# A change to a kernel

A Trainium2 kernel in Tile. Each change is traced through the code before it is run; then its result is given, and at the end why.

## The inputs

From the reference program:

~~~python
D_MODEL = 1024
BATCH = 1
SEQ = 1024
DEPTH = 2
GRID_W = 64
CTX_LEN = 256
EPS = 1e-6
N_MOD = 6
RET_HEADS = 4
RET_DK = 128
RET_DV = 128
RET_CHUNK = 128
ROPE_BASE = 10000.0
FNET_GROUPS = 4
FNET_CH = 128
DN_HEADS = 4
DN_DK = 128
DN_DV = 128
DN_CHUNK = 64
DN_CONV = 3
SGU_GROUPS = 4
SGU_CH = 128
SGU_CHUNK = 128
MOE_GROUPS = 4
MOE_EXP_PER_GROUP = 8
MOE_EXPERTS = MOE_GROUPS * MOE_EXP_PER_GROUP
MOE_TOP_K = 2
MOE_HIDDEN = 512
MOE_BLOCK = 128
RET_QK = RET_HEADS * RET_DK
RET_V = RET_HEADS * RET_DV
FNET_W = FNET_GROUPS * FNET_CH
E_K = RET_QK
E_V = 2 * RET_QK
E_G = 2 * RET_QK + RET_V
E_F = 2 * RET_QK + 2 * RET_V
EVEN_IN = E_F + FNET_W
EVEN_MIX = RET_V + FNET_W
DN_QK = DN_HEADS * DN_DK
DN_V = DN_HEADS * DN_DV
SGU_W = SGU_GROUPS * SGU_CH
O_K = DN_QK
O_V = 2 * DN_QK
O_Z = 2 * DN_QK + DN_V
O_A = O_Z + DN_V
O_U = O_A + 4 * DN_HEADS
O_S = O_U + SGU_W
ODD_IN = O_S + SGU_W
ODD_MIX = DN_V + SGU_W
kernel_name = 'hybrid_prefix_diffusion_block'
F32 = jnp.float32
~~~

The reference program's inputs, by name, type and shape:

~~~text
x: float32 [1, 1024, 1024]
c: float32 [1, 1024]
ctx: float32 [1, 256, 1024]
c_ctx: float32 [1024]
norm1_w: float32 [2, 1024]
norm2_w: float32 [2, 1024]
ada_w: float32 [2, 1024, 6144]
ada_b: float32 [2, 6144]
even_w_in: float32 [1, 1024, 2560]
ret_decay_logit: float32 [1, 2, 4]
ret_gn_w: float32 [1, 512]
even_w_out: float32 [1, 1024, 1024]
odd_w_in: float32 [1, 1024, 3088]
dn_conv_w: float32 [1, 3, 1536]
dn_a_log: float32 [1, 2, 4]
dn_dt_bias: float32 [1, 2, 4]
dn_norm_w: float32 [1, 128]
sgu_w: float32 [1, 4, 128, 128]
sgu_b: float32 [1, 4, 128]
odd_w_out: float32 [1, 1024, 1024]
router_g_w: float32 [2, 1024, 4]
router_g_b: float32 [2, 4]
router_e_w: float32 [2, 1024, 32]
router_e_b: float32 [2, 32]
moe_w_gate: float32 [2, 32, 1024, 512]
moe_w_up: float32 [2, 32, 1024, 512]
moe_w_down: float32 [2, 32, 512, 1024]
final_norm_w: float32 [1024]
~~~

## The kernel

This version passes the check below. Parts that the changes do not touch are left out, as marked.

~~~python
import math
from contextlib import ExitStack
import numpy as np
import concourse.bass as bass
import concourse.tile as tile
from concourse import mybir
F32 = mybir.dt.float32
F32R = mybir.dt.float32r
BF16 = mybir.dt.bfloat16
F16 = mybir.dt.float16
I32 = mybir.dt.int32
AF = mybir.ActivationFunctionType
OP = mybir.AluOpType
AX = mybir.AxisListType
PSUM = bass.MemoryType.PSUM
DRAM = bass.MemoryType.DRAM
P = 128
D = 1024
KD = D // P
NCTX = 256
NLAT = 1024
NTOK = NCTX + NLAT
EPS = 1e-6
BLKS = [(0, 256), (256, 512), (768, 512)]
def host_consts():
# ... lines 26 to 31 left out
    cs, sn = np.cos(ang).T.astype(np.float32), np.sin(ang).T.astype(np.float32)
# ... lines 33 to 53 left out
    for l in range(7):
        b = 1 << l
        blk = (i[:, None] // (2 * b)) == (i[None, :] // (2 * b))
        odd = (i // b) % 2 == 1
        low = blk & odd[:, None] & ~odd[None, :]
        if l == 0:
            mk += [(np.eye(128) - low) / 4096, (np.eye(128) - low.T) / 4096]
        else:
            mk += [(np.eye(128) - low)[:, ~odd] / 4096, (np.eye(128) - low.T)[:, odd] / 4096]
    c["lvl"] = np.concatenate(mk, 1).astype(np.float32)
    c["far"] = np.concatenate([np.where(i[:, None] <= i[None, :], 0.0, -1e30), np.where(i[:, None] >= i[None, :], 0.0, -1e30)], 1).astype(np.float32)
    c["desc"] = np.tile((8.0 - np.arange(8))[None], (128, 1)).astype(np.float32)
    c["iota"] = np.tile(np.arange(128)[None], (128, 1)).astype(np.float32)
# ... lines 67 to 72 stand in the diff
        self.dbg = dbg or {}
    def copy_act(self, out, in_, scale=1.0):
        self.nc.scalar.activation(out, in_, AF.Copy, scale=scale)
    def rsqrt(self, pool, x, n, name, scale=1.0, eps=EPS):
        v = self.nc.vector
        xe = pool.tile([P, n], F32, name=name + "_x", tag=name + "_x")
        xh = pool.tile([P, n], F32, name=name + "_h", tag=name + "_h")
        y = pool.tile([P, n], F32, name=name + "_y", tag=name + "_y")
        s = pool.tile([P, n], F32, name=name + "_s", tag=name + "_s")
        si = pool.tile([P, n], I32, name=name + "_i", tag=name + "_i")
        v.tensor_scalar(out=xe, in0=x, scalar1=scale, scalar2=eps, op0=OP.mult, op1=OP.add)
# ... lines 84 to 86 left out
        for _ in range(3):
# ... lines 88 to 91 left out
    def split(self, pool, raw, shape, name, scale=None):
        hi = pool.tile(shape, F32R, name=name + "h", tag=name + "h")
        lo = pool.tile(shape, F32R, name=name + "l", tag=name + "l")
        if scale is None:
            self.nc.scalar.activation(hi, raw, AF.Copy)
            self.nc.vector.tensor_tensor(out=lo, in0=raw, in1=hi.bitcast(F32), op=OP.subtract)
        else:
            self.nc.scalar.activation(hi, raw, AF.Copy, scale=scale)
            self.nc.vector.scalar_tensor_tensor(out=lo, in0=raw, scalar=scale, in1=hi.bitcast(F32), op0=OP.mult, op1=OP.subtract)
# ... lines 101 to 103 left out
        m(ps, lhsT=lh, rhs=rh, start=start, stop=False)
        m(ps, lhsT=lh, rhs=rl, start=False, stop=False)
        m(ps, lhsT=ll, rhs=rh, start=False, stop=stop)
    def run(self, upto=99):
        tc, nc = self.tc, self.nc
        with ExitStack() as st:
            self.cst = st.enter_context(tc.tile_pool(name="cst", bufs=1))
            self.dr = st.enter_context(tc.tile_pool(name="dr", bufs=1, space=DRAM))
            self.rt = st.enter_context(tc.tile_pool(name="rt", bufs=1))
            self.consts()
            self.ada_setup()
            self.xs = [self.t["ctx"][0, 0:128], self.t["ctx"][0, 128:256]] + [self.t["x"][0, i * 128:(i + 1) * 128] for i in range(8)]
            self.rawn = 2112
            with tc.tile_pool(name="raw", bufs=4, reuse_waits="tile") as self.raw:
                self.layer0_a()
                if upto <= 1:
                    return
                self.layer0_b()
                if upto <= 2:
                    self.nc.sync.dma_start(self.dbg["x1"], self.x1_d)
                    self.nc.sync.dma_start(self.dbg["h2"], self.h2_d)
                    self.nc.sync.dma_start(self.dbg["lgt"], self.lgt)
                    return
                self.layer1_pre()
                self.route(0, 0)
                self.moe(0, 0, self.layer1_ws)
            self.layer1_a()
            self.xs = [self.x2_d[i * P:(i + 1) * P, :] for i in range(10)]
            self.rawn = 2048
            with tc.tile_pool(name="rawb", bufs=4, reuse_waits="tile") as self.raw:
                self.layer1_b()
                self.route(1, 2)
                self.moe(1, 2)
            self.final()
    def consts(self):
# ... lines 139 to 141 left out
        self.id16 = self.cst.tile([P, P], F16, name="id16")
# ... lines 143 to 146 left out
        self.idm = self.cst.tile([P, P], F16, name="idm")
        nc.vector.tensor_scalar(out=self.idm, in0=self.ident, scalar1=-4096.0, scalar2=None, op0=OP.mult)
    def ada_setup(self):
# ... lines 150 to 156 left out
        self.mods = [self.dr.tile([2, 6144], F32, name=f"mod{i}") for i in range(2)]
# ... lines 158 to 161 left out
    def ada_steps(self, layer, blk, pool, ps):
        nc, t = self.nc, self.t
        box = {}
        def step(k):
            w = self.raw.tile([P, self.rawn], F32, name="raw", tag="raw")[:, 0:2048]
            nc.sync.dma_start(w, t["ada_w"][layer, k * P:(k + 1) * P, blk * 2048:(blk + 1) * 2048])
            if k == 0:
# ... lines 169 to 171 left out
                for j in range(4):
                    nc.tensor.matmul(acc[32 * j:32 * j + 32, :], lhsT=self.ident[0:4, j:j + 1].to_broadcast([4, 32]), rhs=b,
# ... lines 174 to 182 left out
            if blk == 0:
# ... lines 184 to 187 left out
                S, A = self.Sc[:, layer], self.Ac[:, layer]
                for i in range(2):
                    nc.vector.tensor_copy(S[:, i].rearrange("p (j q) -> p q j", q=4), tv[:, :, 0:2, i])
                    nc.vector.scalar_tensor_tensor(out=A[:, i].rearrange("p (j q) -> p q j", q=4), in0=tv[:, :, 2:4, i], scalar=1.0,
# ... lines 192 to 197 left out
    def bcast(self, pool, src, name, bufs=None):
        r = pool.tile([P, D], F32, name=name, tag=name, bufs=bufs)
        self.nc.sync.dma_start(r, src.to_broadcast([P, D]))
# ... lines 201 to 210 left out
    def transpose_in(self, ps, x, xt):
        nc = self.nc
        for half in range(2):
# ... lines 214 to 216 left out
            nc.scalar.activation(xt[:, half * 4:half * 4 + 4, :], tp, AF.Copy)
    def norm_T(self, wk, ps, x):
# ... lines 219 to 222 left out
        r = self.rsqrt(wk, ss, 1, "nr", scale=1.0 / D)
# ... lines 224 to 227 left out
    def modulate(self, layer, i, hT, xt):
# ... lines 229 to 235 left out
        nc.scalar.activation(hi, xt, AF.Copy)
        nc.vector.tensor_tensor(out=lo, in0=xt, in1=hi.bitcast(F32), op=OP.subtract)
    def hT_pool(self, st, name):
        hp = st.enter_context(self.tc.tile_pool(name=name, bufs=1, reuse_waits="tile"))
        return [tuple(hp.tile([P, KD, n], F32R, name=f"{name}{x}{b}") for x in "hl") for b, (t0, n) in enumerate(BLKS)]
    def wpiece(self, pool, W, c0, n=2):
# ... lines 242 to 244 left out
        for m in range(n):
            yield self.split(pool, raw[:, :, m * P:(m + 1) * P], [P, KD, P], "w")
    def layer0_a(self):
        tc, nc, t = self.tc, self.nc, self.t
        dr = self.dr
        self.qT_d = dr.tile([512, NTOK], F32, name="qT_d")
        self.kT_d = dr.tile([512, NTOK], F32, name="kT_d")
        self.v_d = dr.tile([NTOK, 512], F32, name="v_d")
        self.gT_d = dr.tile([512, NTOK], F32, name="gT_d")
        self.yT_d = dr.tile([512, NTOK], F32, name="yT_d")
        W = t["even_w_in"][0]
        pool = lambda s, **k: s.enter_context(tc.tile_pool(reuse_waits="tile", **k))
        with ExitStack() as st:
            hT = self.hT_pool(st, "hT")
            wsp = pool(st, name="w", bufs=3)
            sg = pool(st, name="sg", bufs=2)
            ps = pool(st, name="ips", bufs=1, space=PSUM)
            bg = []
            with ExitStack() as s2:
# ... lines 264 to 271 left out
                def wv_half(h):
# ... lines 273 to 275 left out
                    nc.scalar.activation(wvh[:, :, c], raw, AF.Copy)
                    nc.vector.tensor_tensor(out=wvl[:, :, c], in0=raw, in1=wvh[:, :, c].bitcast(F32), op=OP.subtract)
                xt = {}
                for i, f in enumerate(self.ada_steps(0, 0, sg, ps)):
# ... lines 280 to 284 left out
                self.modulate(0, 0, hT, xt.pop(0))
                wv_half(1)
                xt[2] = self.norm_T(wk, ps, xload(2))
                self.modulate(0, 1, hT, xt.pop(1))
                for blk in ((0, 1), (0, 2), (1, 0), (1, 1), (1, 2)):
                    bg += self.ada_steps(*blk, sg, ps)
                for i in range(10):
                    if i + 3 < 10:
                        xt[i + 3] = self.norm_T(wk, ps, xload(i + 3))
                    if i + 2 < 10:
                        self.modulate(0, i + 2, hT, xt.pop(i + 2))
# ... lines 296 to 300 left out
                    e = sg.tile([P, 512], F32, name="e", tag="e")
                    nc.scalar.activation(e, acc, AF.Copy)
                    nc.gpsimd.dma_start(self.v_d[i * P:(i + 1) * P, :], e)
                    if i >= 5:
                        bg.pop(0)()
            self.inproj0(st, hT, W, wsp, sg, ps, bg, pool)
    def inproj0(self, st, hT, W, wsp, sg, ps, bg, pool):
        tc, nc, t = self.tc, self.nc, self.t
        rp = pool(st, name="rp", bufs=1)
        fst = ExitStack()
# ... lines 311 to 320 left out
        seq = [(w, ch) for w in "fgkq" for ch in range(4)]
        for g in range(4):
            ch_todo.setdefault(g + 1, []).append(lambda g=g: ch_todo.setdefault(g + 2, []).insert(0, self.fnet(g, ft[g], fp, ps, chcs, tok, tokc)))
        pieces = None
        ret = None
        for s, (what, ch) in enumerate(seq):
            if what == "k" and ch == 0:
                fst.close()
# ... lines 329 to 331 left out
            if what == "q" and ch == 0:
                ret = self.ret_begin(ps)
            if ch % 2 == 0:
                pieces = self.wpiece(wsp, W, cols[what] + ch * P)
            wh, wl = next(pieces)
            if what == "f":
                ft[ch] = fp.tile([P, NTOK], F32, name="ft", tag="ft")
            for b, (t0, n) in enumerate(BLKS):
# ... lines 340 to 342 left out
                if what == "f":
                    nc.scalar.activation(ft[ch][:, t0:t0 + n], acc[:, 0:n], AF.Copy)
                else:
                    self.evac0(what, ch, b, t0, n, acc, sg, rope)
                if bg and (b or s % 2):
                    bg.pop(0)()
                if ret:
                    ret.pop(0)()
            for f in ch_todo.pop(s, []):
                f()
        for f in bg + ret:
            f()
    def evac0(self, what, ch, b, t0, n, acc, sg, rope):
        nc = self.nc
        e = sg.tile([P, 512], F32, name="e", tag="e")
        dst = {"q": self.qT_d, "k": self.kT_d, "g": self.gT_d}[what]
        if what in "qk" and b > 0:
            l0 = t0 - NCTX
            a = sg.tile([P, 512], F32, name="ra", tag="ra", bufs=1)
# ... lines 362 to 365 left out
        else:
            nc.scalar.activation(e[:, 0:n], acc[:, 0:n], AF.Silu if what == "g" else AF.Copy)
        nc.gpsimd.dma_start(dst[ch * P:(ch + 1) * P, t0:t0 + n], e[:, 0:n])
    def fnet(self, g, ft, fp, ps, chcs, tok, tokc):
# ... lines 370 to 375 left out
        for c2 in range(5):
# ... lines 377 to 379 left out
            nc.scalar.activation(ac if c2 == 0 else X[:, 2 * c2 - 2:2 * c2, :], p, AF.Copy)
        tt(out=gc[:, 0, :], in0=ac[:, 0, :], in1=ac[:, 1, :], op=OP.add)
        tt(out=gc[:, 1, :], in0=ac[:, 0, :], in1=ac[:, 1, :], op=OP.subtract)
        Y = fp.tile([P, 8, 256], F32, name="fx", tag="fx")
        A, S = OP.add, OP.subtract
        c = float(np.sqrt(np.float64(0.5)))
        re, im = slice(0, 128), slice(128, 256)
        tt(out=Y[:, 0:4], in0=X[:, 0:4], in1=X[:, 4:8], op=A)
        tt(out=Y[:, 4:8], in0=X[:, 0:4], in1=X[:, 4:8], op=S)
        Z = fp.tile([P, 8, 256], F32, name="fx", tag="fx")
        tt(out=Z[:, 0:2], in0=Y[:, 0:2], in1=Y[:, 2:4], op=A)
        tt(out=Z[:, 2:4], in0=Y[:, 0:2], in1=Y[:, 2:4], op=S)
        tt(out=Z[:, 4, re], in0=Y[:, 4, re], in1=Y[:, 6, im], op=A)
        tt(out=Z[:, 4, im], in0=Y[:, 4, im], in1=Y[:, 6, re], op=S)
        tt(out=Z[:, 6, re], in0=Y[:, 4, re], in1=Y[:, 6, im], op=S)
        tt(out=Z[:, 6, im], in0=Y[:, 4, im], in1=Y[:, 6, re], op=A)
        M = ac
        tt(out=M[:, 0], in0=Y[:, 5], in1=Y[:, 7], op=S)
        tt(out=M[:, 1], in0=Y[:, 5], in1=Y[:, 7], op=A)
        tt(out=Z[:, 5, re], in0=M[:, 0, re], in1=M[:, 1, im], op=A)
        tt(out=Z[:, 5, im], in0=M[:, 0, im], in1=M[:, 1, re], op=S)
        tt(out=Z[:, 7, re], in0=M[:, 1, re], in1=M[:, 0, im], op=A)
        tt(out=Z[:, 7, im], in0=M[:, 1, im], in1=M[:, 0, re], op=S)
        G = fp.tile([P, 8, 256], F32, name="fx", tag="fx")
        tt(out=G[:, 0], in0=Z[:, 0], in1=Z[:, 1], op=A)
        tt(out=G[:, 4], in0=Z[:, 0], in1=Z[:, 1], op=S)
        tt(out=G[:, 2, re], in0=Z[:, 2, re], in1=Z[:, 3, im], op=A)
        tt(out=G[:, 2, im], in0=Z[:, 2, im], in1=Z[:, 3, re], op=S)
        tt(out=G[:, 6, re], in0=Z[:, 2, re], in1=Z[:, 3, im], op=S)
        tt(out=G[:, 6, im], in0=Z[:, 2, im], in1=Z[:, 3, re], op=A)
        stt = v.scalar_tensor_tensor
        stt(out=G[:, 1], in0=Z[:, 5], scalar=c, in1=Z[:, 4], op0=OP.mult, op1=A)
        stt(out=G[:, 5], in0=Z[:, 5], scalar=-c, in1=Z[:, 4], op0=OP.mult, op1=A)
        stt(out=G[:, 3, re], in0=Z[:, 7, im], scalar=c, in1=Z[:, 6, re], op0=OP.mult, op1=A)
        stt(out=G[:, 3, im], in0=Z[:, 7, re], scalar=-c, in1=Z[:, 6, im], op0=OP.mult, op1=A)
        stt(out=G[:, 7, re], in0=Z[:, 7, im], scalar=-c, in1=Z[:, 6, re], op0=OP.mult, op1=A)
        stt(out=G[:, 7, im], in0=Z[:, 7, re], scalar=c, in1=Z[:, 6, im], op0=OP.mult, op1=A)
        def tokens():
            yT = fp.tile([P, 8, 256], F32, name="fx", tag="fx").rearrange("p a b -> p (a b)")[:, 0:NTOK]
            for q in range(3):
                n = 2 if q == 2 else 4
                p = ps.tile([P, 4, P], F32, name="fdf", tag="tp", bufs=2)
                for j in range(n):
                    src, tab, k1 = (gc, tokc, j) if q == 2 else (G, tok, 4 * q + j)
                    nc.tensor.matmul(p[:, j, :], lhsT=src[:, k1, re], rhs=tab[:, k1, 0, :], start=True, stop=False)
                    nc.tensor.matmul(p[:, j, :], lhsT=src[:, k1, im], rhs=tab[:, k1, 1, :], start=False, stop=True)
# ... lines 426 to 429 left out
                nc.scalar.activation(o, p[:, 0:n, :], AF.Copy)
            nc.gpsimd.dma_start(self.yT_d[g * P:(g + 1) * P, :], yT)
        return tokens
    def decay_tables(self, pool, tmp):
# ... lines 434 to 436 left out
        nc.sync.dma_start(lg, t["ret_decay_logit"].rearrange("a d h -> a (d h)").to_broadcast([P, 8]))
        nc.scalar.activation(lg, lg, AF.Exp, scale=-1.0)
# ... lines 439 to 449 left out
        nc.scalar.activation(self.gch, lg, AF.Exp, scale=128.0)
        E = tmp.tile([P, 2, 4, P], F32, name="dtab2")
# ... lines 452 to 461 left out
    def ret_begin(self, ps):
# ... lines 463 to 468 left out
        with tc.tile_pool(name="dtp", bufs=1, side="right", reuse_waits="tile") as tmp:
            self.decay_tables(b0, tmp)
        order = [1, 0] + list(range(9, 1, -1))
        st = [None]
# ... lines 473 to 598 left out
    def mix_split(self, wk, a, b):
# ... lines 600 to 602 left out
        for j, src in ((4, b), (0, a)):
            nc.scalar.activation(mh[:, j:j + 4], src, AF.Copy)
            nc.vector.tensor_tensor(out=ml[:, j:j + 4], in0=src, in1=mh[:, j:j + 4].bitcast(F32), op=OP.subtract)
        return mh, ml
    def outproj(self, layer, wk, ps, n, mh, ml, wo):
# ... lines 608 to 620 left out
        for nh in range(2):
            op = ps.tile([P, 512], F32, name="op", tag="op", bufs=2)
            for i, k in enumerate((4, 5, 6, 7, 0, 1, 2, 3)):
# ... lines 624 to 632 left out
        r = self.rsqrt(wk, ss, 1, "n2", scale=1.0 / D)
# ... lines 634 to 638 left out
    def router(self, wk, ps, n, h2):
        nc = self.nc
        hT = wk.tile([P, KD, P], F32, name="h2T", tag="h2T", bufs=1)
        for half in range(2):
# ... lines 643 to 645 left out
            nc.scalar.activation(hT[:, half * 4:half * 4 + 4], tp, AF.Copy)
# ... lines 647 to 650 left out
    def chunk_T(self, pool, src, n, tag, bufs=None):
        r = pool.tile([P, 4, P], F32, name=tag, tag=tag, bufs=bufs)
        self.nc.sync.dma_start(r, src.rearrange("(h p) t -> p h t", p=P)[:, :, n * P:(n + 1) * P])
        return r
    def flat(self, pool, src, tag, bufs=None):
        r = pool.tile([P, 4, P], F32, name=tag, tag=tag, bufs=bufs)
        self.nc.sync.dma_start(r.rearrange("p h c -> p (h c)"), src)
        return r
    def route(self, layer, t0):
# ... lines 660 to 662 left out
        NT = 10 - t0
# ... lines 664 to 674 left out
        with ExitStack() as st:
            w = st.enter_context(tc.tile_pool(name="rw", bufs=1))
            ps = st.enter_context(tc.tile_pool(name="rps", bufs=1, space=PSUM))
# ... lines 678 to 690 left out
            def bc(a, *sh):
                return a.to_broadcast([P, *sh])
# ... lines 693 to 702 left out
            d, sg = sm(NT, 4), sm(NT)
            tt(out=d, in0=lg, in1=bc(gm[:, :, None], NT, 4), op=OP.subtract)
            nc.scalar.activation(d, d, AF.Exp)
            red(out=sg, in_=d, op=OP.add, axis=AX.X)
            v.reciprocal(sg, sg)
# ... lines 708 to 715 left out
            tt(out=e2, in0=m2, in1=m1, op=OP.subtract)
# ... lines 717 to 719 left out
            tt(out=w1, in0=w1, in1=sg, op=OP.mult)
# ... lines 721 to 723 left out
            for k, o in ((0, o1), (1, o2)):
                f = sm(NT, 4, 8)
                tt(out=f, in0=bc(og[:, :, :, None], NT, 4, 8), in1=bc(o[:, :, None, :], NT, 4, 8), op=OP.mult)
                oh.append(f.rearrange("p n g e -> p n (g e)"))
# ... lines 728 to 750 left out
            with tc.tile_pool(name="rw2", bufs=4) as w2:
# ... lines 752 to 757 left out
            lf = sm(32)
            v.tensor_copy(lf, ls[:, 0])
            self.slot_index(w, lf, self.sidx, self.gidx, 32)
            nb, ni = sm(32), sm(32, dt=I32)
            ts(out=nb, in0=rk[:, NT], scalar1=127.0, scalar2=None, op0=OP.add)
            v.tensor_copy(ni, nb)
            ts(out=ni, in0=ni, scalar1=7, scalar2=None, op0=OP.arith_shift_right)
            v.tensor_copy(nb, ni)
            ts(out=nb, in0=nb, scalar1=-1.0, scalar2=0.0, op0=OP.add, op1=OP.max)
            cu = [sm(32), sm(32)]
            v.tensor_copy(cu[0], nb)
# ... lines 769 to 778 left out
            tt(out=g2, in0=ge, in1=bc(nb[:, None, :], 20, 32), op=OP.mult)
            red(out=bj, in_=g2, op=OP.add, axis=AX.X)
            tt(out=bj, in0=self.iota[:, 0:20], in1=bj, op=OP.subtract)
# ... lines 782 to 787 left out
    def slot_index(self, w, lf, sidx, gidx, n):
        v = self.nc.vector
        e = w.tile([P, n], F32, name="sl_e", tag="sl_e")
        v.tensor_scalar(out=e, in0=lf, scalar1=0.0, scalar2=1048577.0, op0=OP.is_equal, op1=OP.mult)
        v.scalar_tensor_tensor(out=e, in0=lf, scalar=-1.0, in1=e, op0=OP.add, op1=OP.add)
        v.tensor_copy(sidx, e)
        v.tensor_scalar(out=gidx, in0=sidx, scalar1=1, scalar2=None, op0=OP.arith_shift_right)
    def moe(self, layer, t0, tail=None):
        tc, nc, t = self.tc, self.nc, self.t
        v = nc.vector
        NT = 10 - t0
# ... lines 799 to 801 left out
        self.y2_d = self.dr.tile([2 * NR, D], F32, name=f"y2_d{layer}")
        with ExitStack() as st:
            pool = lambda **k: st.enter_context(tc.tile_pool(reuse_waits="tile", **k))
# ... lines 805 to 811 left out
            for i in range(NX):
                xe.append(xp.tile([P, D], F32, name=f"xe{i}"))
                nc.gpsimd.memset(xe[i], 0.0)
            nw = [0]
            def load(src, w=None):
                if w is None:
# ... lines 818 to 820 left out
                nc.sync.dma_start(w, src.rearrange("o (k p) c -> p (o k) c", p=P))
# ... lines 822 to 831 left out
            def parts(w, after=None):
                for k in range(0, 4, 2):
# ... lines 834 to 836 left out
                    for j in range(2):
                        yield k + j, hi[:, j], lo[:, j]
            def rows_T(x):
                xh = wk.tile([P, KD, P], F32R, name="xTh", tag="xTh")
                xl = wk.tile([P, KD, P], F32R, name="xTl", tag="xTl")
                for h in range(2):
# ... lines 843 to 845 left out
                    nc.scalar.activation(xh[:, h * 4:h * 4 + 4], tp, AF.Copy)
                    v.tensor_tensor(out=xl[:, h * 4:h * 4 + 4], in0=tp, in1=xh[:, h * 4:h * 4 + 4].bitcast(F32), op=OP.subtract)
                return xh, xl
            def gate_up(xT, w, after=[None] * 6):
                acc = []
                for i, nm in enumerate("gu"):
# ... lines 852 to 856 left out
                    acc.append(a)
# ... lines 858 to 868 left out
            def down(aT, w, gate, after=[None] * 6):
                y = wk.tile([P, D], F32, name="ye", tag="ye")
                for h in range(2):
# ... lines 872 to 874 left out
                    nc.scalar.activation(y[:, h * 512:(h + 1) * 512], acc, AF.Copy, scale=gate)
# ... lines 876 to 894 left out
    def moe_rest(self, NT, wk, xp, ps, xe, load, halves, gather, scatter, rows_T, gate_up, act, act_T, down):
# ... lines 896 to 898 left out
        lf = xp.tile([P, 2], F32, name="lfo")
# ... lines 900 to 905 left out
        def slots():
            v.scalar_tensor_tensor(out=sel, in0=self.iota[:, 0:20], scalar=jc, in1=self.ovb, op0=OP.is_equal, op1=OP.mult)
            v.tensor_reduce(out=eb, in_=sel, op=OP.add, axis=AX.X)
            v.tensor_scalar(out=kk, in0=self.key, scalar1=eb, scalar2=None, op0=OP.subtract)
# ... lines 910 to 915 left out
            v.tensor_copy(lf, ls)
            self.slot_index(wk, lf[:, 0:1], si, gi, 1)
# ... lines 918 to 923 left out
        with tc.For_i(0, nov, 1) as j:
# ... lines 925 to 927 left out
            v.tensor_copy(gc, lf[:, 1:2])
# ... lines 929 to 933 left out
    def layer1_pre(self):
        self.wst = ExitStack()
        self.wring = self.wst.enter_context(self.tc.tile_pool(name="wring", bufs=4, side="right", reuse_waits="tile"))
    def layer1_ws(self):
# ... lines 938 to 940 left out
        for cols in ([(2576, 264)], [(2840, 248), (2048, 16)]):
# ... lines 942 to 948 left out
            nc.scalar.activation(hi, raw, AF.Copy)
            nc.vector.tensor_tensor(out=lo, in0=raw, in1=hi.bitcast(F32), op=OP.subtract)
            self.ws.append([w.rearrange("p (k c) -> p k c", k=KD) for w in (hi, lo)])
    def layer1_a(self):
        tc, nc, t = self.tc, self.nc, self.t
        v = nc.vector
        dr = self.dr
        self.x2_d = dr.tile([NTOK, D], F32, name="x2_d")
        self.kT_d = dr.tile([512, NTOK], F32, name="kT1_d")
        self.qT_d = dr.tile([512, NTOK], F32, name="qT1_d")
        self.zT_d = dr.tile([512, NTOK], F32, name="zT1_d")
        self.uT_d = dr.tile([512, NTOK], F32, name="uT1_d")
        self.s_d = dr.tile([NTOK, 512], F32, name="s1_d")
        self.gsT_d = dr.tile([512, NTOK], F32, name="gsT1_d")
        self.v_d = dr.tile([NTOK, 512], F32, name="v1_d")
        self.kx_d = dr.tile([10, P, 1024], F32, name="kx_d")
        self.row_d = dr.tile([3, 80, P], F32, name="row_d")
        self.E_d = dr.tile([20, P, 512], F32, name="E_d")
        self.Eb_d = dr.tile([20, P, 512], F32, name="Eb_d")
        self.U_d = dr.tile([20, P, 512], F32, name="U_d")
        self.qa_d = dr.tile([16, P, 1024], F32, name="qa_d")
        pool = lambda s, **k: s.enter_context(tc.tile_pool(reuse_waits="tile", **k))
        with ExitStack() as st:
            hT = self.hT_pool(st, "hU")
            raw = pool(st, name="raw1", bufs=2)
            cp = pool(st, name="cp1", bufs=1)
            sg = pool(st, name="sg1", bufs=2)
            ps = pool(st, name="ips1", bufs=1, space=PSUM)
            self.abt = cp.tile([P, 10, 16], F32, name="abt")
            with ExitStack() as s2:
                wk = pool(s2, name="nx1", bufs=2)
                G2 = None
                for i in range(10):
# ... lines 982 to 984 left out
                    self.inproj_s(sg, ps, i, hT)
            self.inproj1(st, hT, raw, cp, sg, ps, pool)
        self.wst.close()
    def combine(self, wk, ps, i, G2):
# ... lines 989 to 1002 left out
        r = self.rsqrt(wk, ss, 1, "nr", scale=1.0 / D)
        nc.scalar.activation(y[:, 1], x, AF.Copy, scale=r)
# ... lines 1005 to 1007 left out
    def inproj_s(self, sg, ps, i, hT):
# ... lines 1009 to 1011 left out
        if i == 1:
# ... lines 1013 to 1016 left out
            ac = sg.tile([16, 256], F32, name="ac", tag="e")
            nc.scalar.activation(ac, acc[0:16, 0:256], AF.Copy)
# ... lines 1019 to 1024 left out
        s = sg.tile([P, 512], F32, name="s", tag="e")
        for half, w in enumerate(self.ws):
# ... lines 1027 to 1034 left out
    def sgu(self, sg, ps, i, wsT, sb):
        nc = self.nc
        v = nc.vector
        s = self.flat(sg, self.s_d[i * P:(i + 1) * P, :], "e")
        s6 = sg.tile([P, 4, 6], F32, name="s6", tag="s6")
        mv = sg.tile([P, 4, 2], F32, name="mv", tag="mv")
        for g in range(4):
            v.bn_stats(out=s6[:, g, :], in_=s[:, g, :])
            v.bn_aggr(out=mv[:, g, :], in_=s6[:, g, :])
        r = self.rsqrt(sg, mv[:, :, 1], 4, "sr")
        for g in range(4):
            v.tensor_scalar(out=s[:, g, :], in0=s[:, g, :], scalar1=mv[:, g, 0:1], scalar2=r[:, g:g + 1], op0=OP.subtract, op1=OP.mult)
        tp = ps.tile([P, 4, P], F32, name="tp", tag="tp", bufs=2)
        for g in range(4):
# ... lines 1049 to 1054 stand in the diff
        W = t["odd_w_in"][0]
        cw = cp.tile([P, 12, 3], F32, name="cw")
        for j in range(3):
# ... lines 1058 to 1082 stand in the diff
                    r = raw.tile([P, KD, P], F32, name="raw1", tag="raw1")
                    nc.sync.dma_start(r, W[:, c0 + ch * P:c0 + ch * P + P].rearrange("(k p) c -> p k c", p=P))
                    w = self.wring.tile([P, 2112], F32R, name="wr", tag="ws")[:, 0:2048].rearrange("p (s k c) -> p s k c", s=2, k=KD)
                    nc.scalar.activation(w[:, 0], r, AF.Copy)
                    v.tensor_tensor(out=w[:, 1], in0=r, in1=w[:, 0].bitcast(F32), op=OP.subtract)
                    yield what, ch, conv, w
        it = pieces()
        nxt = next(it)
        nb = 0
        while nxt:
            what, ch, conv, w = nxt
            nxt = next(it, None)
            for b, (t0, n) in enumerate(BLKS):
                if b == 0 and what not in "kv":
                    continue
                acc = ps.tile([P, 512], F32, name="acc", tag="acc", bufs=3)
                for k in range(KD):
                    self.mm3(acc[:, 0:n], w[:, 0, k, :], w[:, 1, k, :], hT[b][0][:, k, :], hT[b][1][:, k, :], k == 0, k == KD - 1)
                if conv is None:
                    e = sg.tile([P, 512], F32, name="e", tag="e")
                    nc.scalar.activation(e, acc, AF.Silu if what == "z" else AF.Gelu)
# ... lines 1104 to 1127 stand in the diff
        L = NCTX if b == 0 else NLAT
        if b < 2:
            self.xr = sg.tile([P, NLAT + 2], F32, name="xr", tag="xr")
            v.memset(self.xr[:, 0:1], 0.0)
            v.memset(self.xr[:, L + 1:L + 2], 0.0)
        xr = self.xr
        o = 1 + (512 if b == 2 else 0)
        nc.scalar.activation(xr[:, o:o + n], acc[:, 0:n], AF.Copy)
        if b == 1:
            return
        y = sg.tile([P, NLAT], F32, name="cy", tag="cy", bufs=1)[:, 0:L]
        c = conv + ch
# ... lines 1140 to 1144 left out
        if what == "v":
            for j in range(0, L // P, 4):
# ... lines 1147 to 1150 left out
                e = sg.tile([P, 4, P], F32, name="e", tag="e")
                nc.scalar.activation(e[:, 0:m], tp[:, 0:m], AF.Copy)
                t0 = g0 + j * P
                nc.gpsimd.dma_start(self.v_d[t0:t0 + m * P, ch * P:(ch + 1) * P].rearrange("(m p) c -> p m c", p=P), e[:, 0:m])
        else:
            nc.gpsimd.dma_start((self.kT_d if what == "k" else self.qT_d)[ch * P:(ch + 1) * P, g0:g0 + L], y)
    def dn_gates(self, cp, gp, ps):
# ... lines 1158 to 1160 left out
        al = gp.tile([P, 8], F32, name="al")
        dt = gp.tile([P, 8], F32, name="dtb")
        nc.sync.dma_start(al, t["dn_a_log"].rearrange("a d h -> a (d h)").to_broadcast([P, 8]))
        nc.sync.dma_start(dt, t["dn_dt_bias"].rearrange("a d h -> a (d h)").to_broadcast([P, 8]))
        tri = gp.tile([P, 3, P], F32, name="tri3")
# ... lines 1166 to 1168 left out
        self.far = gp.tile([P, 2, P], F32, name="far")
        nc.sync.dma_start(self.far, t["k_far"].rearrange("p (d c) -> p d c", d=2))
        def T(name, pool=gp):
            return pool.tile([P, 10, 8], F32, name=name)
        x, u, gl = T("gx_"), T("gu_"), T("gl_")
        self.beta, self.G, self.eg, self.et, self.el, self.c1 = [T(n, rt) for n in ("dbeta", "dG", "deg", "det", "del", "dc1")]
        bc = lambda a: a[:, None, :].to_broadcast([P, 10, 8])
# ... lines 1176 to 1179 left out
        nc.scalar.activation(u, u, AF.Exp, scale=-1.0)
        nc.scalar.activation(self.beta, self.abt[:, :, 8:16], AF.Exp, scale=-1.0)
# ... lines 1182 to 1189 left out
            nc.tensor.matmul(g[:, 0, :, 4 * d:4 * d + 4], lhsT=tri[:, d], rhs=gl[:, :, 4 * d:4 * d + 4], start=True, stop=True)
        nc.tensor.matmul(g[:, 1], lhsT=tri[:, 2], rhs=gl, start=True, stop=True)
        v.tensor_copy(self.G, g[:, 0])
        nc.scalar.activation(self.eg, g[:, 0], AF.Exp)
        nc.scalar.activation(self.el, g[:, 1], AF.Exp)
        v.tensor_tensor(out=x, in0=g[:, 1], in1=self.G, op=OP.subtract)
        nc.scalar.activation(self.et, x, AF.Exp)
        v.scalar_tensor_tensor(out=self.c1, in0=self.beta, scalar=-1.0, in1=self.eg, op0=OP.mult, op1=OP.mult)
        tp = ps.tile([80, 3, P], F32, name="gtp", tag="tp", bufs=2)
        for j, src in enumerate((self.G, self.beta, self.eg)):
            nc.tensor.transpose(tp[:, j, :], src.rearrange("p a b -> p (a b)"), self.ident)
        rw = gp.tile([80, 3, P], F32, name="rw_")
        v.tensor_copy(rw, tp)
        nc.gpsimd.dma_start(self.row_d.rearrange("j r c -> r j c"), rw)
    def dn_row(self, pool, j, n, d, tag, bufs=None):
        r = pool.tile([P, 4, P], F32, name=tag, tag=tag, bufs=bufs)
        src = self.row_d[j, n * 8 + d * 4:n * 8 + d * 4 + 4, :].rearrange("(a r) c -> a (r c)", a=1)
        self.nc.sync.dma_start(r.rearrange("p h c -> p (h c)"), src.to_broadcast([P, 512]))
# ... lines 1208 to 1222 stand in the diff
    def dn_prep_begin(self, pp):
        self.pm = {}
        for l in range(1, 7):
            for d in range(2):
                p = self.pm[l, d] = pp.tile([P, 4, P], F16, name=f"pm{l}{d}")
                self.nc.vector.tensor_copy(p, self.id16[:, None, :].to_broadcast([P, 4, P]))
    def dn_prep(self, pp, ps, n):
        nc = self.nc
        v = nc.vector
        b4 = lambda a: a[:, :, None].to_broadcast([P, 4, P])
        m4 = lambda a, w=P: a[:, None, :].to_broadcast([P, 4, w])
        kT = self.chunk_T(pp, self.kT_d, n, "kT1")
        tp = ps.tile([P, 4, P], F32, name="tp", tag="tp", bufs=2)
        for h in range(4):
            nc.tensor.transpose(tp[:, h, :], kT[:, h, :], self.ident)
        kx = pp.tile([P, 2, 4, P], F32, name="kx1", tag="kx1")
        ss = pp.tile([P, 4], F32, name="kss", tag="kss")
        nc.scalar.activation(kx[:, 0], tp, AF.Square)
# ... lines 1241 to 1246 stand in the diff
        nc.scalar.activation(kx[:, 0], tp, AF.Copy)
        nc.gpsimd.dma_start(self.kx_d[n], kx.rearrange("p s h c -> p (s h c)"))
# ... lines 1249 to 1268 stand in the diff
                Tc = self.half(T[d], l, d)
                for h in range(4):
                    nc.tensor.matmul(blk(pq[:, d])[:, h], lhsT=A[d][:, h, :], rhs=Tc[:, h], start=True, stop=True)
                v.tensor_tensor(out=self.half(self.pm[l, d], l, d), in0=blk(pq[:, d]), in1=blk(m4(self.lvc[:, l - 1, d, :], 64)), op=OP.mult)
            for d in range(2):
                tu = ps.tile([P, 2, 4, 64], F32, name="tu", tag="tu", bufs=2)
                pm = self.pm[l, d]
                pc, Uc = self.half(pm, l, d), self.half(U[d], l, 1 - d)
                for h in range(4):
                    nc.tensor.matmul(blk(tu[:, 0])[:, h], lhsT=U[d][:, h, :], rhs=pc[:, h], start=True, stop=True)
                for h in range(4):
# ... lines 1280 to 1303 stand in the diff
    def dn_attn(self, pp, ps, n):
        nc = self.nc
        v = nc.vector
        m = n - 2
        qT = self.chunk_T(pp, self.qT_d, n, "kT1")
        kx = self.flat(pp, self.kx_d[n, :, 0:512], "kq1")
        sq = pp.tile([P, 4, P], F32, name="sq1", tag="R32")
        nc.scalar.activation(sq, qT, AF.Square)
        pq = ps.tile([P, 4], F32, name="qn", tag="tp", bufs=2)
# ... lines 1313 to 1325 stand in the diff
    def layer1_b(self):
        tc, nc, t = self.tc, self.nc, self.t
        v = nc.vector
        pool = lambda s, **k: s.enter_context(tc.tile_pool(reuse_waits="tile", **k))
        with ExitStack() as st:
            b1 = pool(st, name="c1", bufs=1)
            ck = pool(st, name="ck", bufs=2)
            wk = pool(st, name="cw", bufs=1)
            ps = pool(st, name="cps", bufs=1, space=PSUM)
            nw = b1.tile([P, 1], F32, name="dnw")
            nc.sync.dma_start(nw, t["dn_norm_w"].rearrange("a p -> p a"))
            S = [ck.tile([P, 4, P], F32, name=f"S{d}", bufs=1) for d in range(2)]
            self.OF = {}
            o0, o1 = list(range(10)), [1, 0] + list(range(9, 1, -1))
# ... lines 1340 to 1343 left out
            def out_step():
# ... lines 1345 to 1348 left out
                if 0 < i < 9:
                    hh[i - 1] = self.outproj(1, wk, ps, todo[i - 1], *mm.pop(i - 1), wo)
                if i > 1:
                    self.router(wk, ps, todo[i - 2], hh.pop(i - 2))
            for j in range(10):
                for d, n in ((0, o0[j]), (1, o1[j])):
                    self.dn_chunk(ck, ps, n, d, S[d], j)
                    if n >= 2:
                        left[n] -= 1
                        if left[n] == 0:
                            todo.append(n)
# ... lines 1360 to 1364 left out
            while at[0] < 10:
                out_step()
    def dn_chunk(self, wk, ps, n, d, S, j):
# ... lines 1368 to 1370 left out
        b4 = lambda a: a[:, :, None].to_broadcast([P, 4, P])
# ... lines 1372 to 1374 left out
        vv = self.flat(wk, self.v_d[n * P:(n + 1) * P, :], "vv")
        U = self.flat(wk, self.U_d[2 * n + d], "U")
# ... lines 1377 to 1384 left out
        for h in range(4):
            nc.tensor.matmul(p[:, h, :], lhsT=U[:, h, :], rhs=vv[:, h, :], start=True, stop=True)
        vn = U
        nc.scalar.activation(vn, p, AF.Copy)
# ... lines 1389 to 1405 left out
        if m >= 0:
            if n in self.OF:
                v.tensor_tensor(out=self.OF[n], in0=o, in1=self.OF[n], op=OP.add)
            else:
                self.OF[n] = wk.tile([P, 4, P], F32, name=f"OF{n}", bufs=1)
                nc.scalar.activation(self.OF[n], o, AF.Copy)
    def dn_out(self, wk, ps, n):
# ... lines 1413 to 1415 left out
        b4 = lambda a: a[:, :, None].to_broadcast([P, 4, P])
# ... lines 1417 to 1429 left out
        r = self.rsqrt(wk, ss, 4, "qr", scale=1.0 / 128)
# ... lines 1431 to 1437 left out
    def final(self):
        tc, nc, t = self.tc, self.nc, self.t
        v = nc.vector
        with tc.tile_pool(name="fin", bufs=3, reuse_waits="tile") as wk, tc.tile_pool(name="fin1", bufs=1, reuse_waits="tile") as w1:
            fw = self.bcast(w1, t["final_norm_w"].rearrange("(a d) -> a d", a=1), "fw")
            G2 = self.bcast(w1, self.mod_row(1, 0, 5), "G2")
            for i in range(8):
# ... lines 1445 to 1453 left out
                r = self.rsqrt(wk, ss, 1, "nr", scale=1.0 / D)
# ... lines 1455 to 1459 left out
def kernel(**inputs):
# ... lines 1461 to 1473 left out
    with tile.TileContext(nc) as tc:
        Emit(tc, t, out).run()
    r = _run(nc, [arrays], core_ids=[0])
    return r.results[0]["out_0"]
~~~

## The check

Each version is built for the chip and then run in the instruction-level simulator with its race detector on. The run must end, and the outputs must be finite and agree with the reference within bounds. A version can fail by a data race, a semaphore race, a deadlock, NaN or inf, wrong values, a read of memory that it has not written, or a refusal by the build. The simulator fills memory that was never written with NaN and refuses most reads of bytes that still belong to an earlier tile. Tile gives a tile its slot at its first write; tiles of one tag take their slots in the order in which the code first writes them, while other ready work may be reordered; a deadlock over slots is found when the kernel is built.

## Change 1, to the kernel above

~~~diff
--- before.py
+++ after.py
@@ -67,6 +67,16 @@
     c["tokv"] = (2.0 * (np.arange(10)[None] * 128 + i[:, None]) + 1).astype(np.float32)
     return c
 CONSTS = host_consts()
+class Lane:
+    def __init__(self, gens, n):
+        self.wait, self.live, self.n = list(gens), [], n
+    def run(self, times):
+        for _ in range(times):
+            while self.wait and len(self.live) < self.n:
+                self.live.append(self.wait.pop(0))
+            if not self.live:
+                return
+            self.live = [g for g in self.live if next(g, 0) is None]
 class Emit:
     def __init__(self, tc, t, out, dbg=None):
         self.tc, self.nc, self.t, self.out = tc, tc.nc, t, out
@@ -1049,6 +1059,7 @@
             nc.tensor.matmul(tp[:, g, :], lhsT=s[:, g, :], rhs=wsT[:, g, :], start=True, stop=True)
         v.tensor_tensor(out=s, in0=tp, in1=sb, op=OP.add)
         nc.gpsimd.dma_start(self.gsT_d.rearrange("(g p) t -> p g t", p=P)[:, :, i * P:(i + 1) * P], s)
+        yield
     def inproj1(self, st, hT, raw, cp, sg, ps, pool):
         tc, nc, t = self.tc, self.nc, self.t
         v = nc.vector
@@ -1058,25 +1069,28 @@
             nc.sync.dma_start(cw[:, :, j], t["dn_conv_w"][0, j:j + 1, :].rearrange("a (b p) -> p (a b)", p=P))
         self.lv0 = cp.tile([P, 2, P], BF16, name="lv0")
         self.lvc = cp.tile([P, 6, 2, 64], BF16, name="lvc")
-        gst = ExitStack()
-        gp = pool(gst, name="gp", bufs=1)
-        lf = gp.tile([P, 1024], F32, name="lvf")
-        nc.sync.dma_start(lf, t["k_lvl"])
-        v.tensor_copy(self.lv0, lf[:, 0:256].rearrange("p (d c) -> p d c", d=2))
-        v.tensor_copy(self.lvc, lf[:, 256:1024].rearrange("p (l d c) -> p l d c", l=6, d=2))
-        wsT = gp.tile([P, 4, P], F32, name="wsT")
+        gp = pool(st, name="gp", bufs=1)
+        pp = pool(st, name="pp1", bufs=1)
+        for j, dst in enumerate((self.lv0[:, 0], self.lv0[:, 1]) + tuple(self.lvc[:, l] for l in range(6))):
+            lf = pp.tile([P, 512], F32, name="lvf", tag="E1", bufs=3)[:, 0:P]
+            nc.sync.dma_start(lf, t["k_lvl"][:, j * P:(j + 1) * P])
+            v.tensor_copy(dst, lf if j < 2 else lf.rearrange("p (d c) -> p d c", d=2))
+        wsT = cp.tile([P, 4, P], F32, name="wsT")
         wsr = sg.tile([P, 4, P], F32, name="e", tag="e")
         nc.sync.dma_start(wsr, t["sgu_w"][0].rearrange("g p q -> p g q"))
         tp = ps.tile([P, 4, P], F32, name="tp", tag="tp", bufs=2)
         for g in range(4):
             nc.tensor.transpose(tp[:, g, :], wsr[:, g, :], self.ident)
         nc.scalar.activation(wsT, tp, AF.Copy)
-        sb = gp.tile([P, 4, P], F32, name="sb")
+        sb = cp.tile([P, 4, P], F32, name="sb")
         nc.sync.dma_start(sb, t["sgu_b"].rearrange("a g p -> a (g p)").to_broadcast([P, 512]).rearrange("q (g p) -> q g p", g=4))
         self.dn_gates(cp, gp, ps)
-        bg = [lambda n=n, d=d: self.dn_decay(gp, n, d) for n in range(10) for d in range(2)]
-        bg += [lambda n=n: self.sgu(sg, ps, n, wsT, sb) for n in range(2, 10)]
-        pst = ExitStack()
+        self.dn_prep_begin(pp)
+        order = (0, 1, 9, 2, 8, 3, 7, 4, 6, 5)
+        decay = Lane([self.dn_decay(pp, n, d) for n in order for d in range(2)], 1)
+        prep = Lane([self.dn_prep(pp, ps, n) for n in order], 2)
+        sgu = Lane([self.sgu(sg, ps, n, wsT, sb) for n in range(2, 10)], 1)
+        attn = Lane([self.dn_attn(pp, ps, n) for n in order if n >= 2], 1)
         def pieces():
             for what, c0, conv in (("k", 512, 4), ("v", 1024, 8), ("q", 0, 0), ("z", 1536, None), ("u", 2064, None)):
                 for ch in range(4):
@@ -1104,24 +1118,17 @@
                     nc.gpsimd.dma_start((self.zT_d if what == "z" else self.uT_d)[ch * P:(ch + 1) * P, t0:t0 + n], e)
                 else:
                     self.conv1(sg, ps, what, ch, b, n, conv, cw, acc)
-                q = 2 if what == "k" else (1 if nb % 2 else 0)
-                for _ in range(min(q, len(bg))):
-                    bg.pop(0)()
                 nb += 1
-            if what == "k" and ch == 3:
-                for f in bg:
-                    f()
-                gst.close()
-                pp = pool(pst, name="pp1", bufs=1)
-                self.dn_prep_begin(pp)
-                bg = []
-                for n in (0, 1, 9, 2, 8, 3, 7, 4, 6, 5):
-                    bg += [lambda n=n: self.dn_prep(pp, ps, n)]
-            if what == "q" and ch == 3:
-                bg += [lambda n=n: self.dn_attn(pp, ps, n) for n in range(2, 10)]
-        for f in bg:
-            f()
-        pst.close()
+                if what == "k":
+                    decay.run(2)
+                    continue
+                prep.run(2)
+                if nb % 4 == 0:
+                    sgu.run(1)
+                if what in "zu":
+                    attn.run(1)
+        for lane in (decay, prep, sgu, attn):
+            lane.run(999)
     def conv1(self, sg, ps, what, ch, b, n, conv, cw, acc):
         nc = self.nc
         v = nc.vector
@@ -1208,15 +1215,16 @@
         return r
     def dn_decay(self, gp, n, d):
         nc = self.nc
-        g = self.dn_row(gp, 0, n, d, "E1", bufs=2)
-        br = self.dn_row(gp, 1, n, d, "br1", bufs=2)
+        g = self.dn_row(gp, 0, n, d, "E1", bufs=3)
+        br = self.dn_row(gp, 1, n, d, "br1", bufs=1)
         for h in range(4):
             c = d * 4 + h
             nc.vector.scalar_tensor_tensor(out=g[:, h, :], in0=g[:, h, :], scalar=self.G[:, n, c:c + 1], in1=self.far[:, d, :], op0=OP.subtract, op1=OP.min)
         nc.scalar.activation(g, g, AF.Exp)
-        nc.gpsimd.dma_start(self.E_d[2 * n + d], g.rearrange("p h c -> p (h c)"))
-        nc.gpsimd.tensor_tensor(out=br, in0=g, in1=br, op=OP.mult)
+        nc.scalar.dma_start(self.E_d[2 * n + d], g.rearrange("p h c -> p (h c)"))
+        nc.vector.tensor_tensor(out=br, in0=g, in1=br, op=OP.mult)
         nc.gpsimd.dma_start(self.Eb_d[2 * n + d], br.rearrange("p h c -> p (h c)"))
+        yield
     def half(self, a, l, odd):
         b = 1 << l
         return a.rearrange("p h (n t b) -> p h n t b", t=2, b=b)[:, :, :, odd, :]
@@ -1241,6 +1249,7 @@
         v.tensor_reduce(out=ss, in_=kx[:, 0], op=OP.add, axis=AX.X)
         r = self.rsqrt(pp, ss, 4, "kr")
         v.tensor_tensor(out=kx[:, 1], in0=tp, in1=b4(r), op=OP.mult)
+        yield
         tp = ps.tile([P, 4, P], F32, name="tp", tag="tp", bufs=2)
         for h in range(4):
             nc.tensor.transpose(tp[:, h, :], kx[:, 1, h, :], self.ident)
@@ -1249,20 +1258,24 @@
         kk = ps.tile([P, 4, P], F32, name="kk", tag="tp", bufs=2)
         for h in range(4):
             nc.tensor.matmul(kk[:, h, :], lhsT=kx[:, 0, h, :], rhs=kx[:, 0, h, :], start=True, stop=True)
+        yield
         A, Al, T, U = {}, {}, {}, {}
         for d in range(2):
-            AT = self.flat(pp, self.Eb_d[2 * n + d], "E1", bufs=2)
+            AT = self.flat(pp, self.Eb_d[2 * n + d], "E1", bufs=3)
             A[d], Al[d], T[d], U[d] = [pp.tile([P, 4, P], F16, name=f"{x}16{d}", tag=f"{x}16{d}", bufs=2) for x in ("A", "L", "T", "U")]
             v.tensor_tensor(out=AT, in0=kk, in1=AT, op=OP.mult)
             nc.gpsimd.affine_select(out=AT, in_=AT, pattern=[[0, 4], [1, P]], base=0, channel_multiplier=-1, compare_op=OP.not_equal, fill=1.0)
             nc.scalar.activation(A[d], AT, AF.Copy, scale=4096.0)
             v.scalar_tensor_tensor(out=Al[d], in0=AT, scalar=4096.0, in1=A[d], op0=OP.mult, op1=OP.subtract)
             v.tensor_tensor(out=U[d], in0=A[d], in1=m4(self.lv0[:, 1 - d, :]), op=OP.mult)
+        yield
+        for d in range(2):
             tq = ps.tile([P, 4, P], F16, name="tq", tag="tu", bufs=2)
             for h in range(4):
                 nc.tensor.transpose(tq[:, h, :], U[d][:, h, :], self.id16)
             nc.scalar.activation(T[d], tq, AF.Copy)
         for l in range(1, 7):
+            yield
             pq = ps.tile([P, 2, 4, 64], F32, name="pq", tag="pq")
             blk = lambda a: a.rearrange("p h (n b) -> p h n b", b=1 << l)
             for d in range(2):
@@ -1280,24 +1293,30 @@
                     nc.tensor.matmul(blk(tu[:, 1])[:, h], lhsT=pm[:, h, :], rhs=Uc[:, h], start=True, stop=True)
                 nc.scalar.activation(self.half(T[d], l, d), blk(tu[:, 0]), AF.Copy)
                 nc.scalar.activation(Uc, blk(tu[:, 1]), AF.Copy)
+        yield
+        Rh, Rl, Wd = {}, {}, {}
         for d in range(2):
             p = ps.tile([P, 4, P], F32, name="rs", tag="tu", bufs=2)
             for h in range(4):
                 nc.tensor.matmul(p[:, h, :], lhsT=A[d][:, h, :], rhs=T[d][:, h, :], start=True, stop=False)
                 nc.tensor.matmul(p[:, h, :], lhsT=Al[d][:, h, :], rhs=T[d][:, h, :], start=False, stop=False)
                 nc.tensor.matmul(p[:, h, :], lhsT=self.idm, rhs=self.id16, start=False, stop=True)
-            Rh, Rl, Wd = [pp.tile([P, 4, P], F16, name=x, tag=x) for x in ("Rh", "Rl", "Wd")]
-            nc.scalar.activation(Rh, p, AF.Copy, scale=-1.0)
-            v.scalar_tensor_tensor(out=Rl, in0=p, scalar=-1.0, in1=Rh, op0=OP.mult, op1=OP.subtract)
+            Rh[d], Rl[d], Wd[d] = A[d], Al[d], T[d]
+            nc.scalar.activation(Rh[d], p, AF.Copy, scale=-1.0)
+            v.scalar_tensor_tensor(out=Rl[d], in0=p, scalar=-1.0, in1=Rh[d], op0=OP.mult, op1=OP.subtract)
+        yield
+        for d in range(2):
             p = ps.tile([P, 4, P], F32, name="rw", tag="tu", bufs=2)
             for h in range(4):
-                nc.tensor.matmul(p[:, h, :], lhsT=Rh[:, h, :], rhs=U[d][:, h, :], start=True, stop=True)
-            nc.scalar.activation(Wd, p, AF.Copy, scale=1.0 / 4096)
+                nc.tensor.matmul(p[:, h, :], lhsT=Rh[d][:, h, :], rhs=U[d][:, h, :], start=True, stop=True)
+            nc.scalar.activation(Wd[d], p, AF.Copy, scale=1.0 / 4096)
+        yield
+        for d in range(2):
             p = ps.tile([P, 4, P], F32, name="ru", tag="tu", bufs=2)
             for h in range(4):
-                nc.tensor.matmul(p[:, h, :], lhsT=Rh[:, h, :], rhs=U[d][:, h, :], start=True, stop=False)
-                nc.tensor.matmul(p[:, h, :], lhsT=Rl[:, h, :], rhs=U[d][:, h, :], start=False, stop=False)
-                nc.tensor.matmul(p[:, h, :], lhsT=Rh[:, h, :], rhs=Wd[:, h, :], start=False, stop=True)
+                nc.tensor.matmul(p[:, h, :], lhsT=Rh[d][:, h, :], rhs=U[d][:, h, :], start=True, stop=False)
+                nc.tensor.matmul(p[:, h, :], lhsT=Rl[d][:, h, :], rhs=U[d][:, h, :], start=False, stop=False)
+                nc.tensor.matmul(p[:, h, :], lhsT=Rh[d][:, h, :], rhs=Wd[d][:, h, :], start=False, stop=True)
             R = pp.tile([P, 4, P], F32, name="R32", tag="R32")
             v.scalar_tensor_tensor(out=R, in0=p, scalar=1.0 / 4096, in1=U[d], op0=OP.mult, op1=OP.add)
             nc.gpsimd.dma_start(self.U_d[2 * n + d], R.rearrange("p h c -> p (h c)"))
@@ -1313,13 +1332,14 @@
         for h in range(4):
             nc.tensor.matmul(pq[:, h:h + 1], lhsT=sq[:, h, :], rhs=self.one, start=True, stop=True)
         v.tensor_copy(self.rq[:, m, :], self.rsqrt(pp, pq, 4, "kr"))
+        yield
         p = ps.tile([P, 4, P], F32, name="kq", tag="tp", bufs=2)
         for h in range(4):
             nc.tensor.matmul(p[:, h, :], lhsT=kx[:, h, :], rhs=qT[:, h, :], start=True, stop=True)
         for d in range(2):
             qa = pp.tile([P, 2, 4, P], F32, name="qa1", tag="kx1", bufs=1)
-            E = self.flat(pp, self.E_d[2 * n + d], "E1", bufs=2)
-            eg = self.dn_row(pp, 2, n, d, "E1", bufs=2)
+            E = self.flat(pp, self.E_d[2 * n + d], "E1", bufs=3)
+            eg = self.dn_row(pp, 2, n, d, "br1", bufs=1)
             nc.gpsimd.tensor_tensor(out=qa[:, 0], in0=qT, in1=eg, op=OP.mult)
             v.tensor_tensor(out=qa[:, 1], in0=p, in1=E, op=OP.mult)
             nc.gpsimd.dma_start(self.qa_d[2 * m + d], qa.rearrange("p s h c -> p (s h c)"))
~~~

### Trace

1. The diff, in order.
   - `Lane`: a round-robin driver over generators; `run(times)` makes `times` rounds of `next`.
   - `sgu`: a trailing `yield`.
   - `inproj1`: `gp` and `pp` now share the scope `st`. The `lvf` loads go through tag `E1` (3 slots), and `wsT` and `sb` move to `cp`. Four lanes (`decay` 1, `prep` 2, `sgu` 1, `attn` 1) replace the list `bg`.
   - Loop tail: `decay.run(2)` and `continue` for "k"; otherwise `prep.run(2)`, `sgu` on `nb % 4 == 0`, `attn` for "z" and "u". A final `run(999)` of each lane follows.
   - `dn_decay`: `E1` 3 slots, `br1` 1 slot, the store of `E_d` on the scalar queue, the product on vector, a trailing `yield`.
   - `dn_prep`: yields between stages; `Rh`, `Rl`, `Wd` reuse the tiles of `A`, `Al`, `T`.
   - `dn_attn`: one `yield`; `eg` moves to tag `br1`.

2. The table loads. Each `lf` is `[P, 512]` cut to 128 columns; eight loads cover columns 0 to 1023 of `k_lvl`. j 0 and 1 fill `lv0[:, 0]` and `lv0[:, 1]`; j 2 to 7 fill `lvc[:, 0..5]`, reshaped to 2 by 64. That equals the old layout of 256 plus 768 columns. Closed.

3. How many stages does `dn_prep` have? The segments are: norm; transpose and `kk`; `A/Al/U`; `tq`; six levels; `rs`; `rw`; `ru`. That is 13. Two chunks stay aligned, so a pair takes rounds 1–13, 14–26, 27–39, 40–52 and 53–65. The pairs are (0,1), (9,2), (8,3), (7,4), (6,5).

4. Trips of the block loop: "k" has 4 × 3 = 12, "v" 12, "q" 4 × 2 = 8, "z" 8, "u" 8. The 36 trips after "k" each make two rounds of `prep`, 72 rounds, enough for 65. `attn` starts at trip 21 (counted after "k"), with segment 1 on odd trips and segment 2 on even ones: 16 calls for 8 chunks.

5. Does `kx1`, with one slot, lock up two live preps? The first chunk fills `kx` in round 1, and the second's first write waits for the first chunk's stage 2. In tag `tp` (2 slots) the second chunk's `tp` keeps one slot. The first chunk's stage-2 `tp` and then `kk` pass through the other. `kk` reads `kx[:, 0]`, so `kx` is then released once its store is done, and the second chunk goes on. Slots come from a free pool, so this closes.

6. Does `kT1`, shared by `kT` and the `qT` that `dn_attn` now holds across its yield, close a cycle? A cycle would need a prep stage 1 emitted between the two segments of one attn. Stage 1 falls in rounds 40 (trip 20) and 53 (trip 27, before that trip's attn segment 1). At trip 26 attn has just finished a second segment. No stage 1 lies between, so it closes.

7. `Rh[d], Rl[d], Wd[d] = A[d], Al[d], T[d]`: `Rh` overwrites `A[d]` after the `rs` matmuls that read it, and `Wd` overwrites `T[d]` after its last read there. The tracked write-after-read dependencies order these. `Rl` replaces `Al` likewise. Closed.

8. Engine legality. `nc.scalar.dma_start` of `E_d` is a plain same-dtype store; the Trainium skill's DMA page allows plain DMAs from ACT. `br` is SBUF times SBUF on vector, all starting at partition 0. Both are legal.

9. Who writes `Eb_d` before `prep` reads it? The old code drained all 20 decays (`for f in bg: f()`) before the first `dn_prep`. That drain is removed, so the lane's count must cover it. The filter is `self.live = [g for g in self.live if next(g, 0) is None]`. A `dn_decay` generator does its whole body on the first `next` and stops at the trailing `yield`, returning None, so it stays live. The second `next` runs to the end, yields the default 0, and it is dropped. One decay thus costs two rounds, the second emitting nothing.

10. By hand: first "k" trip, `decay.run(2)`: round one emits (n=0, d=0); round two only retires it. Second trip: (0, 1). Sixth: (9, 1), after (1, 0), (1, 1) and (9, 0). Twelfth and last: (3, 1). So 12 of 20 decays are emitted, for n = 0, 1, 9, 2, 8, 3. Is the lane driven again before the end? Only `if what == "k"` calls it inside the loop; the next call is `for lane in (decay, ...)` after all trips. So the decays of 7, 4, 6, 5 are emitted after every other piece.

11. First reader of a missing row: pair (7, 4), segment 3, round 42, trip 21 (the first "z" trip): `AT = self.flat(pp, self.Eb_d[2 * n + d], "E1", bufs=3)` with n = 7, d = 0 loads `Eb_d[14]`. The only write of that row is in `dn_decay(pp, 7, 0)`, emitted later. Could the tile framework put that write first? Dependencies follow the code's order, so the later write is a write-after-read behind this load. Row 14 of `Eb_d` was never written, and the `dr` pool has one buffer and its own tile, so it holds only the NaN fill. `E_d[14]` is read the same way by attn of chunk 7 at trip 29.

12. Does the value reach anything? In the code, `v.tensor_tensor(out=AT, in0=kk, in1=AT, op=OP.mult)` passes what this load brings on into `A`, `U` and then `U_d[14]`, which `dn_chunk` loads. It is not masked away.

13. `sgu` pays the same double round, but its remainder runs in the final loop, before `gsT_d` is used by the later `layer1_b`. `E1` in prep stage 3 is released within each stage. Neither adds a fault. The space total cannot be formed, because pool sizes are left out.

14. Weighing. The load of `Eb_d[14]` ahead of its only writer is certain on every schedule. The slot questions of steps 5 and 6 closed. The forecast is a read of DRAM scratch that was never written; its NaN fill appearing downstream is the nearest other description of the same event.

Verdict before the run: it reads memory that it has not written, or goes out of bounds (chance of passing: 4 in 100).

### Result

The version produced NaN or inf.

~~~text
NonfiniteError: Eb_d_11582 has 65536 nan elements, 100%
~~~

## Trying a fix

Steps 9 to 11 found it: `Eb_d_11582` is `self.Eb_d`, and 65536 NaN elements, 100%, are one whole P × 512 row, first `Eb_d[14]`. Twenty two-round decays need 40 rounds within the 12 "k" trips. `sgu`, with the same miscount (step 13), needs two rounds per call.

~~~diff
--- before.py
+++ after.py
@@ -1121,9 +1121,9 @@
                 nb += 1
                 if what == "k":
-                    decay.run(2)
+                    decay.run(4)
                     continue
                 prep.run(2)
                 if nb % 4 == 0:
-                    sgu.run(1)
+                    sgu.run(2)
                 if what in "zu":
                     attn.run(1)
~~~

Twelve "k" trips now give 48 rounds, so the last of the 20 decays is emitted in the tenth trip, before any `dn_prep` or `dn_attn` reads its row. No tile or slot count changes. The eight `sgu` bodies move to every fourth trip; each takes one `tp` tile and frees it within its body. The remaining risk is a slot cycle from that new order, or a fault that the NaN stop hid. Chance of passing: 87 in 100.

The patched version passed the check.

The pass confirms that with `decay.run(4)` every row read is written first, and that the new order closes no slot cycle; the patched version was not run on a chip. It cures the fault and keeps the lanes. "need 40 rounds" is one too many: the twentieth decay is emitted in round 39. `sgu.run(2)` mends pacing, not an unwritten read, and no run tested it alone.

## Why change 1 failed

The rule is that a load must come after the store of its row in the code's order, because dependencies follow that order; a store emitted later is placed behind the load. Before the change, two pops per "k" block kept it, and the drain before the first `dn_prep` would have run any decay still left. By the code a chip would load the row before its only writer too, and would use whatever DRAM held: harm.

The trace in hindsight. Steps 9 to 11 decided it: two rounds per decay, twelve emitted, chunk 7 loaded first.

Step 9 is false in "The old code drained all 20 decays (`for f in bg: f()`)": `q = 2` over twelve "k" blocks pops 24 of 28 entries, so the 20 decays run inside the loop and the drain runs four `sgu` calls. What was lost was chiefly the rate.

Step 11 is false in "by attn of chunk 7 at trip 29": the `E_d` load follows the `yield`, so it falls in segment 2, trip 30.

Step 10 goes too far in "after every other piece": the final loop drives `decay` first, and nine `sgu` rounds have emitted only five of the eight `sgu` calls, so three of them come after these decays. The verdict has the right load but the wrong class: the run reported NaN, which step 14 had as the nearest other description.

The same late emission leaves all eight rows of chunks 7, 4, 6 and 5 unwritten when they are read, in `Eb_d` by `dn_prep` and in `E_d` by `dn_attn`.

A deadlock over slots is found when the kernel is built, and this version was built and ran, so the result bears out that the slot questions of steps 5 and 6 close. Step 13's use of `gsT_d` rests on left-out lines.

To carry over. When a queue of calls becomes generators driven a fixed number of rounds, count the rounds each generator costs, including the one that only retires a trailing `yield`. Then check that every producer is emitted before the first consumer's load of its row.
